# A change to a kernel

A Trainium2 kernel in raw Bass. Each change is traced through the code before it is run; then its result is given, and at the end why.

## The inputs

From the reference program:

~~~python
D_MODEL = 1024
BATCH = 1
SEQ = 512
DEPTH = 2
CHUNK = 64
Q_BLOCK = 128
EPS = 1e-6
NEG_INF = -1e30
MLA_HEADS = 8
QK_NOPE = 64
QK_ROPE = 32
V_HEAD = 64
Q_LORA = 256
KV_LORA = 128
ROPE_THETA = 10000.0
MLA_WIDTH = MLA_HEADS * V_HEAD
POOL_WINDOWS = (2, 4, 8, 16)
POOL_GROUPS = 4
POOL_GROUP_DIM = 64
POOL_WIDTH = POOL_GROUPS * POOL_GROUP_DIM
POOL_MAX_WIN = 16
SGU_BLOCK = 128
SGU_GROUPS = 4
SGU_GROUP_DIM = 64
SGU_WIDTH = SGU_GROUPS * SGU_GROUP_DIM
CONV_K = 3
CONV_WIDTH = 256
N_BRANCH = 4
D_FF = ((8 * D_MODEL + 3 * 256 - 1) // (3 * 256)) * 256
IN_SIZES = (Q_LORA, KV_LORA, QK_ROPE, POOL_WIDTH, SGU_WIDTH, SGU_WIDTH,
            CONV_WIDTH, CONV_WIDTH, CONV_WIDTH, N_BRANCH * D_MODEL)
IN_WIDTH = sum(IN_SIZES)
N_A = DEPTH // 2
N_B = DEPTH - N_A
LEFT_CHUNKS = 8
BAND = (LEFT_CHUNKS + 1) * CHUNK
PAD = LEFT_CHUNKS * CHUNK
D_RNN = D_MODEL
LRU_BLOCKS = 8
LRU_BW = D_RNN // LRU_BLOCKS
CONV_W = 4
LRU_C = 8.0
N_HEADS = 16
HEAD_DIM = D_MODEL // N_HEADS
def setup_inputs(seed=0):
    out = dict(first_inputs(seed))
    for name, value in second_inputs(seed + 1).items():
        if name != "x":
            out[name + "_2"] = value
    return out
def setup_inputs(seed=0):
    import zlib
    import numpy as np
    out = dict(_drawn_inputs(seed))
    spreads = {}
    factors = {'g_cq': 6.738,
     'g_ckv': 4.102,
     'a_norm_2': 4.298,
     'a_conv_b_2': 3.94,
     'a_b_gate_2': 8.0,
     'kv_norm_2': 8.0,
     'k_norm_2': 8.0,
     'b_norm_2': 8.0,
     'b_q_norm_2': 8.0,
     'b_rel_bias_2': 8.0}
    for name, (base, spread) in spreads.items():
        noise = np.random.default_rng([zlib.crc32(name.encode()), seed]).standard_normal(out[name].shape)
        drawn = base * np.exp(spread * noise) if base else spread * noise
        out[name] = __import__('jax').numpy.asarray(drawn.astype(out[name].dtype))
    for name, factor in factors.items():
        out[name] = (out[name] * factor).astype(out[name].dtype)
    return out
~~~

## The kernel

This version passes the check below. Parts that the changes do not touch are left out, as marked.

~~~python
import concourse.bass as bass
from concourse import mybir
from contextlib import ExitStack
F32 = mybir.dt.float32
F32R = mybir.dt.float32r
ALU = mybir.AluOpType
ACT = mybir.ActivationFunctionType
AX = mybir.AxisListType
P = 128
S = 512
D = 1024
DT = D // P
# ... lines 13 to 19 left out
HS = S // 2
S1_, S2_, S4_, S3_ = range(4)
COPY_G, COPY_R1, COPY_V, COPY_R2 = range(4)
BANK_Q, BANK_G, BANK_V, BANK_R = 4, 5, 6, 7
WSLOTS = 4
AHEAD = 2
L1 = 2
H1, NOPE, ROPE, VH = 8, 64, 32, 64
QK = NOPE + ROPE
FT = 22
CHUNKS = (8, 8, 6)
U_IN, U_SLOTS, U_YA, U_OUT = 18, 6 * H1 - 1, DT // 2, DT
U_FFN = 2 * FT + DT * len(CHUNKS)
U_LAYER = U_IN + U_SLOTS + U_YA + U_OUT + U_FFN
QK0, UV1 = 14, 17
S_OUTS, S_PARTS = tuple(8 * h + h // 2 for h in range(H1)), tuple(2 * h + h // 2 for h in range(H1))
N_OUT1, N_PART = 2 + 4 + S_OUTS[-1] + 7 + DT, 1 + S_PARTS[-1] + 2 + U_YA
# ... lines 37 to 43 stand in the diff
U_SECOND = U_AIN + U_AGATE + U_AOUT + U_MLP + U_K + U_V + U_Q + U_O + U_MLP
NU = L1 * U_LAYER + U_SECOND
B2 = L1 * U_LAYER
_names = []
for _l in range(L1):
# ... lines 49 to 58 left out
for _n, _t, _pe in [x for l in range(L1) for x in ((f"pre_mix{l}", 8, l > 0), (f"cq{l}", 2, False), (f"ckv{l}", 1, False),
# ... lines 60 to 68 left out
for _n, _t, _v in [x for l in range(L1) for x in ((f"pre_mix{l}", 8, 0), (f"cq{l}", 2, 0), (f"ckv{l}", 1, 1), (f"pool{l}", 2, 0),
                                                 (f"sgu{l}", 2, 1), (f"conv{l}", 2, 1), (f"att{l}", H1 // 2, 0),
                                                 (f"pre_ffn{l}", 8, 0), (f"ffn{l}", FT, 1))] + [
# ... lines 72 to 77 left out
def build(nc, xT, w_all, vecs, cossin, win_fix, pool_w, sgu_wT, sgu_b, sgu_g, bias2, outT):
# ... lines 79 to 87 left out
    KB = 1024
# ... lines 89 to 133 left out
    fa = at("fa", [P, 2, S], F32, o3 + 16 * KB)
# ... lines 135 to 137 left out
    T_hi = at("T_hi", [P, 4, 4, HS], F32R, o1)
    T_raw = at("T_raw", [P, 4, 4, HS], F32, o1 + 16 * KB)
    T_lo = at("T_lo", [P, 4, 4, HS], F32R, o1 + 16 * KB)
# ... lines 141 to 170 left out
    with ctx:
        ps = ctx.enter_context(nc.psum_tensor("ps", [P, 8, S], F32))
        def sem(n):
            return ctx.enter_context(nc.semaphore(n))
        w_loaded = [sem(f"w_loaded{i}") for i in range(WSLOTS)]
        w_hi_ready, w_lo_ready, w_used, unit_out = sem("w_hi_ready"), sem("w_lo_ready"), sem("w_used"), sem("unit_out")
        w_lo_half = sem("w_lo_half")
        consts_loaded, consts_made = sem("consts_loaded"), sem("consts_made")
        x_loaded = [sem(f"x_loaded{k}") for k in range(DT)]
        tables_loaded = sem("tables_loaded")
        layer_loaded = sem("layer_loaded")
        x_done = sem("x_done")
        sqp_ready, sq_pooled = sem("sqp_ready"), sem("sq_pooled")
        g_lin = sem("g_lin")
        gelu_in, cq_root = sem("gelu_in"), sem("cq_root")
        sq_ready, sq_added, ssum_ready, std_ready = sem("sq_ready"), sem("sq_added"), sem("ssum_ready"), sem("std_ready")
        src_ready = sem("src_ready")
        hi_ready = sem("hi_ready")
        lo_ready = sem("lo_ready")
        chain = sem("chain")
        a_chain = sem("a_chain")
        part_mm, out_free = sem("part_mm"), sem("out_free")
        br_mm, br_act, br_vec = sem("br_mm"), sem("br_act"), sem("br_vec")
        s_ready, max_ready, exp_done, s_free = sem("s_ready"), sem("max_ready"), sem("exp_done"), sem("s_free")
        p_ready, t_done, pt_a, pt_v, pv_done = sem("p_ready"), sem("t_done"), sem("pt_a"), sem("pt_v"), sem("pv_done")
        sig_done = sem("sig_done")
        merged, merged_hi, merged_lo = sem("merged"), sem("merged_hi"), sem("merged_lo")
        f_lin, f_act = sem("f_lin"), sem("f_act")
        lru_act, lru_vec = sem("lru_act"), sem("lru_vec")
        lru_mm, lru_sig, lru_tanh, lru_exp = sem("lru_mm"), sem("lru_sig"), sem("lru_tanh"), sem("lru_exp")
        rec_tap, lru_sq = sem("rec_tap"), sem("lru_sq")
        lru_sum, lru_root, gelu_done = sem("lru_sum"), sem("lru_root"), sem("gelu_done")
        eps_ready = sem("eps_ready")
        post_inv, post_turned = sem("post_inv"), sem("post_turned")
        hn_sq, hn_mm, hn_mean, hn_root, hn_inv, hn_row, hn_turned, hn_done = (
            sem("hn_sq"), sem("hn_mm"), sem("hn_mean"), sem("hn_root"), sem("hn_inv"), sem("hn_row"), sem("hn_turned"), sem("hn_done"))
        inv_wide = sem("inv_wide")
# ... lines 208 to 214 stand in the diff
        def v(name, k=0, n=1):
            return V[:, VCOL[name] + k:VCOL[name] + k + n]
        def f(ap):
            return ap.bitcast(F32)
        def score(j, lo, hi):
# ... lines 220 to 264 left out
        UAO = B2 + DT + U_AGATE + DT
# ... lines 266 to 269 left out
        U_GELU = tuple(B2 + i for i in (9, 10, 12, 13, 14, 15, 16, 17))
        UM0 = UAO + U_AOUT
        UK = UM0 + U_MLP
        UVV = UK + U_K
        UQ = UVV + U_V
# ... lines 275 to 281 stand in the diff
            return w_loaded[c % WSLOTS], (u - (c % WSLOTS)) * (16 // WSLOTS) + 16
        def sums_of(t, w, o, n=1):
# ... lines 284 to 297 stand in the diff
            eng.dma_start(V[:], vecs).then_inc(consts_loaded, 16)
            eng.dma_start(w_raw[:, 0, :], w_all[0]).then_inc(w_loaded[0], 16)
            for k in range(DT):
                eng.dma_start(X[:, k, :], xT[k * P:(k + 1) * P, :]).then_inc(x_loaded[k], 16)
            for s in range(1, WSLOTS):
                eng.dma_start(w_raw[:, s, :], w_all[s]).then_inc(w_loaded[s], 16)
            eng.dma_start(CS[:], cossin).then_inc(tables_loaded, 16)
            eng.dma_start(winfix[:], win_fix).then_inc(tables_loaded, 16)
            with eng.Fori(1, NU // WSLOTS) as i:
                for s in range(WSLOTS):
                    eng.wait_ge(w_used, i * WSLOTS + (s - WSLOTS + 1))
                    eng.dma_start(w_raw[:, s, :], w_all[bass.ds(i * WSLOTS + s, 1)].rearrange("o p n -> (o p) n")).then_inc(w_loaded[s], 16)
            for k in range(DT):
                eng.wait_ge(x_done, XDONE["mlp1"] + k + 1)
                eng.dma_start(outT[k * P:(k + 1) * P, :], X[:, k, :]).then_inc(stored, 16)
            eng.wait_ge(stored, 16 * DT)
        @block.gpsimd
        def _(eng):
            made = [0]
            def make(ins):
                made[0] += 1
                ins.then_inc(consts_made, 1)
                eng.wait_ge(consts_made, made[0])
            make(eng.memset(ident[:], 0.0))
            make(eng.affine_select(out=ident[:], in_=ident[:], compare_op=ALU.not_equal, fill=1.0, base=0,
                                   pattern=[[-1, P]], channel_multiplier=1))
            make(eng.memset(ones[:], 1.0))
            make(eng.memset(ones64[:], 0.0))
            make(eng.memset(ones64[0:64, 0:64], 1.0))
            make(eng.memset(ones64[64:128, 64:128], 1.0))
            for rows, value, lo in ((Qh[96:128, :], 1.0, 0), (Kh[96:128, :], NEG, 64)):
                make(eng.memset(rows, value))
                make(eng.affine_select(out=rows, in_=rows, compare_op=ALU.is_ge, fill=0.0, base=-lo,
                                       pattern=[[1, S]], channel_multiplier=-P))
                make(eng.affine_select(out=rows, in_=rows, compare_op=ALU.is_ge, fill=0.0, base=lo + 63,
                                       pattern=[[-1, S]], channel_multiplier=P))
            def low(u, s):
                eng.wait_ge(w_hi_ready, u + 1)
                nc.gpsimd.tensor_tensor(w_lo[:, s, 0:UNIT // 2], w_raw[:, s, 0:UNIT // 2], f(w_hi[:, s, 0:UNIT // 2]),
                                        ALU.subtract).then_inc(w_lo_half, 1)
                nc.gpsimd.tensor_tensor(w_lo[:, s, UNIT // 2:UNIT], w_raw[:, s, UNIT // 2:UNIT], f(w_hi[:, s, UNIT // 2:UNIT]),
                                        ALU.subtract).then_inc(w_lo_ready, 1)
            def lows(a, b):
                first, last = -(-a // WSLOTS), b // WSLOTS
                for u in range(a, first * WSLOTS):
                    low(u, u % WSLOTS)
                with eng.Fori(first, last) as i:
                    for s in range(WSLOTS):
                        low(i * WSLOTS + s, s)
                for u in range(last * WSLOTS, b):
                    low(u, u % WSLOTS)
            def pooled(name):
                n, b, pb, t, on_pe = NORMS[name]
                eng.wait_ge(std_ready, n)
                for k in range(t - 1):
                    eng.wait_ge(sqp_ready, pb + k + 1)
                    if k == 0:
                        i = nc.gpsimd.tensor_copy(ACC[:], SQ[:, k % 2, :])
                    else:
                        eng.wait_ge(sq_pooled, pb + k)
                        i = nc.gpsimd.tensor_tensor(ACC[:], ACC[:], SQ[:, k % 2, :], ALU.add)
                    i.then_inc(sq_pooled, 1)
                eng.wait_ge(sq_pooled, pb + t - 1)
                eng.sem_inc(sq_pooled, 1)
            def low_pair(n, U0, i, w):
                u, q, c = pair_unit(U0, i, w), pair_at(n, i, w), U0 + 4 + 4 * w
                s2, s1 = c % WSLOTS, (c + 1) % WSLOTS
                eng.wait_ge(w_hi_ready, u + 2)
                eng.wait_ge(st_sum, q * 4 + 3)
                nc.gpsimd.tensor_tensor(w_lo[:, s1, S:UNIT], w_raw[:, s1, S:UNIT], f(w_hi[:, s1, S:UNIT]), ALU.subtract).then_inc(w_lo_half, 1)
                eng.wait_ge(st_sum, q * 4 + 4)
                nc.gpsimd.tensor_tensor(w_lo[:, s2, S:UNIT], w_raw[:, s2, S:UNIT], f(w_hi[:, s2, S:UNIT]), ALU.subtract).then_inc(w_lo_half, 1)
                nc.gpsimd.tensor_tensor(w_lo[:, s1, 0:S], w_raw[:, s1, 0:S], f(w_hi[:, s1, 0:S]), ALU.subtract).then_inc(w_lo_ready, 1)
                for m, o in enumerate((S1_, S2_, S4_, S3_)):
                    if m < 3:
                        eng.wait_ge(st_hi, q * 3 + (m + 1))
# ... lines 374 to 390 stand in the diff
                        window(i, w)
                for w in range(2):
                    window(QUARTERS - 1, w)
                for u in range(U0 + 60, U0 + U_MLP):
                    low(u, u % WSLOTS)
            at = 0
            for name, u0 in DOUBLE:
# ... lines 398 to 404 stand in the diff
            low(UO + 1, 1)
            def widened(h):
                eng.wait_ge(inv_ready, h + 1)
                if h >= 2:
                    eng.wait_ge(t_done, 2 * H1 + h - 1)
# ... lines 410 to 412 left out
            widened(1)
            for h in range(H2):
                if h + 2 < H2:
                    widened(h + 2)
                eng.wait_ge(hi_ready, SPLIT["att2"] + h + 1)
# ... lines 418 to 424 stand in the diff
            def split_weights(u, c):
                if isinstance(u, int) and u >= NU:
                    return
                act.wait_ge(w_loaded[c % WSLOTS], (u - (c % WSLOTS)) * (16 // WSLOTS) + 16)
                nc.scalar.activation(w_hi[:, c % WSLOTS, :], w_raw[:, c % WSLOTS, :], ACT.Copy).then_inc(w_hi_ready, 1)
            def tick(u, c=None):
                split_weights(u + AHEAD, (u if c is None else c) + AHEAD)
# ... lines 432 to 486 left out
            def attention(g0, heads):
# ... lines 488 to 491 left out
                for g in range(g0, g0 + heads):
                    h = g - g0
                    if h in (3, 6):
                        tick(UO + (h > 3))
# ... lines 496 to 555 left out
            for l in range(L1):
# ... lines 557 to 631 left out
                def ffn(size, off, u0, i, ticked=0, last=False, amid=()):
                    for j in range(size):
# ... lines 634 to 639 left out
                        nc.scalar.activation(fb[:, j % 2, :], fa[:, j % 2, :], ACT.Silu).then_inc(f_act, 1)
                        if j < len(amid):
                            tick(amid[j])
                        act.wait_ge(src_ready, e + (1 + SRC[f"ffn{l}"] - l * FT))
# ... lines 644 to 751 left out
            def tokens_split(n, k):
                nc.scalar.activation(T_raw[:, 0:3:2, k, :], X[:, k, :].rearrange("p (h c) -> p h c", c=HS), ACT.Copy,
                                     scale=v(f"mlp{n}", k)).then_inc(t_raw, 1)
# ... lines 755 to 759 left out
            def mlp(n, U0):
                x_tile(f"mlp{n}", "b_out" if n else "a_out")(DT - 1)
                tick(U0)
                norm_root(f"mlp{n}", D)
                def hi_second(i, w):
                    u, c = pair_unit(U0, i, w), U0
                    act.wait_ge(*loads(u, c))
                    nc.scalar.activation(w_hi[:, c % WSLOTS, S:UNIT], w_raw[:, c % WSLOTS, S:UNIT], ACT.Copy).then_inc(w_hi_ready, 1)
                def hi_unit(i, w, j):
                    split_weights(pair_unit(U0, i, w, j), U0 + j)
                def hi_sum(i, w, o, m=1):
                    act.wait_ge(st_sum, pair_at(n, i, w) * 4 + (o + m))
                    nc.scalar.activation(E_hi[:, w % 2, o:o + m, :], sums_of(E_raw, w, o, m), ACT.Copy).then_inc(st_hi, 1)
                def copied(i, w, which):
                    q, u = pair_at(n, i, w), pair_unit(U0, i, w)
                    if which == COPY_G:
                        if not isinstance(q, int) or q:
# ... lines 777 to 781 left out
                        act.wait_ge(st_mm, q * 4 + (1 if which == COPY_V else 2))
                    b = {COPY_G: BANK_G, COPY_V: BANK_V}.get(which, BANK_R)
                    nc.scalar.activation(cp[:, which, :], ps[:, b, 0:HS], ACT.Copy).then_inc(st_copy, 1)
                def squared(i, w, a):
                    act.wait_ge(st_lin, pair_at(n, i, w) * 2 + (a + 1))
# ... lines 787 to 794 stand in the diff
                def window(i, w, last=False):
                    hi_unit(i, w, 3)
                    copied(i, w, COPY_G)
                    copied(i, w, COPY_R1)
                    copied(i, w, COPY_V)
                    if last:
                        hi_unit(i, w, 4)
                        hi_unit(i, w, 5)
                    else:
                        hi_second(i, w + 1)
                        hi_unit(i, w, 5)
                        hi_sum(i, w + 1, S1_)
                        hi_sum(i, w + 1, S2_)
                    copied(i, w, COPY_R2)
                    if not last:
                        hi_sum(i, w + 1, S4_, 2)
                    squared(i, w, 0)
                    if not last:
                        hi_unit(i, w, 6)
                    squared(i, w, 1)
                def hi_tokens(*ts):
# ... lines 816 to 840 stand in the diff
                        window(i, w)
                window(QUARTERS - 1, 0)
                window(QUARTERS - 1, 1, True)
                split_weights(U0 + 62, U0 + 62)
                for k in range(7):
                    if n == 0:
                        x_tile("kv_norm", "mlp0")(k)
                    if k in (1, 3, 5):
                        split_weights(U0 + 63 + k // 2, U0 + 63 + k // 2)
            mlp(0, UM0)
# ... lines 851 to 898 left out
            for k in range(DT):
                if k >= 2:
                    tick(UO + k)
# ... lines 902 to 905 left out
            mlp(1, UM1)
        @block.tensor
        def _(pe):
# ... lines 909 to 913 left out
            def unit(u, c, out, xh, xl, tiles, free, ready=None, squares=None, step=1, made=lo_ready, by_half=False):
                pe.wait_ge(w_lo_half if by_half else w_lo_ready, u + 1)
                if free is not None:
                    pe.wait_ge(unit_out, free)
                s = c % WSLOTS
                for k in range(tiles):
                    if squares:
                        squares(k)
                    if ready is not None:
                        pe.wait_ge(made, ready + (step * (k + 1)))
                    if by_half and k == tiles // 2:
                        pe.wait_ge(w_lo_ready, u + 1)
                    m = three(out, w_hi[:, s, k * P:(k + 1) * P], w_lo[:, s, k * P:(k + 1) * P], xh(k), xl(k), k == 0, k == tiles - 1)
                m.then_inc(w_used, 1)
# ... lines 928 to 937 left out
            def in_pairs(u0, xh, xl, made, ready):
# ... lines 939 to 941 left out
                for k in range(DT):
                    pe.wait_ge(made, ready + k + 1)
                    first = product(u0, k, xh, xl)
                    second = product(u0 + 1, k, xh, xl)
                    if k == DT - 1:
                        first.then_inc(w_used, 1)
# ... lines 948 to 972 left out
            def join_late(u0, n, xh, xl, ready, wide=5, late=1):
                last = u0 + n - 1
                pe.wait_ge(w_lo_ready, last)
                pe.wait_ge(unit_out, last - 4)
                for k in range(wide):
# ... lines 978 to 980 left out
                    if k == late:
                        pe.wait_ge(w_lo_ready, last + 1)
                        pe.wait_ge(unit_out, last - 3)
# ... lines 984 to 993 left out
            Hh, Hl = (lambda k: H_hi[:, k, :]), (lambda k: H_lo[:, k, :])
# ... lines 995 to 1084 left out
            def o_tile(k):
                s = UO % WSLOTS
                if k == 0:
                    pe.wait_ge(w_lo_ready, UO + 1)
# ... lines 1089 to 1178 left out
            for l in range(L1):
# ... lines 1180 to 1192 left out
                gemm(w0 + 7, 3, Hh, Hl)
# ... lines 1194 to 1199 left out
                gemm(w0 + 10, 2, Hh, Hl)
# ... lines 1201 to 1207 left out
                gemm(w0 + 12, 1, Hh, Hl)
# ... lines 1209 to 1214 left out
                gemm(w0 + 13, 1, Hh, Hl)
                pe.wait_ge(lo_ready, SPLIT[f"pool{l}"] + 2)
                project(l, w0 + QK0, 0, 1)
                gemm(w0 + a_unit(14), 2, Hh, Hl)
# ... lines 1219 to 1235 left out
                together(U["ffn"], 4, Hh, Hl, SPLIT[f"pre_ffn{l}"], f"pre_ffn{l}")
                def ffn(size, u0, i, e, first=0):
                    for j in range(first, 2 * size):
                        u = u0 + j if i is None else i * 24 + (u0 + j)
                        unit(u, u0 + j, ps[:, (u0 + j) % 4, :], Hh, Hl, 8, u - 3, by_half=0 < first == j)
# ... lines 1241 to 1248 left out
            together(B2, 4, Hh, Hl, SPLIT["a_norm"], "a_norm")
            def rec_unit(k):
                unit(U_REC[k], U_REC[k], ps[:, (B2 + k) % 4, :], Hh, Hl, 8, B2 + k - 3, by_half=k == 4)
            def gelu_unit(n):
# ... lines 1253 to 1256 left out
                unit(U_GELU[n], U_GELU[n], ps[:, n % 4, :], Hh, Hl, 8, None)
# ... lines 1258 to 1289 left out
            def tokens(t):
                return (lambda k: T_hi[:, t, k, :]), (lambda k: T_lo[:, t, k, :])
# ... lines 1292 to 1294 left out
            def mlp(n, U0):
# ... lines 1296 to 1298 left out
                def sum_part(w, o):
                    return E_hi[:, w % 2, o, :], sums_of(E_lo, w, o)[:, 0, :]
                def down(c, a, b, y0, start=True, stop=True):
                    wh, wl = slot_part(c, a)
                    for k in range(4):
# ... lines 1304 to 1310 stand in the diff
                    def half_down(d):
                        j = 2 + d // 2
                        if d == 0:
                            pe.wait_ge(unit_out, u)
                            if w % 2 == 0:
# ... lines 1316 to 1328 stand in the diff
                        pe.wait_ge(st_lin, q * 2)
# ... lines 1330 to 1363 stand in the diff
                window(QUARTERS - 1, 0)
                window(QUARTERS - 1, 1, last=True)
                u, q = U0 + 56, pair_at(n, QUARTERS - 1, 1)
                pe.wait_ge(unit_out, u)
                pe.wait_ge(w_lo_half, u + 3)
                down(u + 2, 0, 0, 0, stop=False)
                pe.wait_ge(w_lo_ready, u + 3)
                down(u + 2, 1, 1, 0, stop=False).then_inc(w_used, 1)
                pe.wait_ge(lo_ready, SPLIT[f"mlp{n}"] + 32)
                for c, banks in ((u + 3, (2, 3)), (u + 4, (BANK_Q, BANK_G)), (u + 5, (0, 1))):
# ... lines 1374 to 1376 left out
                    down(c, 0, banks[0], 4, start=c < u + 5).then_inc(d_mm, 1)
                    pe.wait_ge(w_lo_ready, c + 1)
                    down(c, 1, banks[1], 4, start=c < u + 5).then_inc(w_used, 1)
                unit(u + 6, u + 6, ps[:, 2, :], Yh, Yl, 8, u + 3)
                unit(u + 7, u + 7, ps[:, 3, :], Yh, Yl, 8, u + 4)
            mlp(0, UM0)
# ... lines 1383 to 1406 left out
            unit(UK, UK, ps[:, UK % 4, :], Hh, Hl, 8, UK - 1, SPLIT["kv_norm"])
# ... lines 1408 to 1413 left out
            for t in range(1, 8):
                if t >= 4:
                    pe.wait_ge(hn_sq, t - 3)
                unit(UK + t, UK + t, ps[:, t % 4, :], Hh, Hl, 8, UK + t - 3 if t < 4 else None, squares=between(t))
            for half in range(2):
                for q in range(4):
# ... lines 1420 to 1426 left out
                    for k in range(2):
# ... lines 1428 to 1434 left out
                        for i in range(4):
                            t = slice(i * P, (i + 1) * P)
                            first, last = q == 0 and k == 0, q == 3 and k == 1
                            o = ps[:, V_BANK[half][i], :]
                            MM(o, H_hi[:, 2 * q + k, t], wh, start=first, stop=False)
                            MM(o, H_hi[:, 2 * q + k, t], wl, start=False, stop=False)
                            m = MM(o, H_lo[:, 2 * q + k, t], wh, start=False, stop=last)
                    m.then_inc(w_used, 1)
            for t in range(8):
# ... lines 1444 to 1449 left out
                unit(UQ + t, UQ + t, ps[:, 4 + t % 2, :], Hh, Hl, 8, None, SPLIT["b_norm"] if t == 0 else None, squares=between(8 + t))
# ... lines 1451 to 1460 left out
            gemm(UO + 1, DT - 1, Yh, Yl)
            mlp(1, UM1)
        @block.vector
        def _(dve):
# ... lines 1465 to 1485 left out
            def lo_gain(split, k, src, gain, hi, lo):
                dve.wait_ge(hi_ready, SPLIT[split] + k + 1)
                VE.scalar_tensor_tensor(lo, src, gain, f(hi), ALU.mult, ALU.subtract).then_inc(lo_ready, 1)
# ... lines 1489 to 1644 left out
            def attended(l):
                def low(m):
                    dve.wait_ge(merged_hi, l * DT + m + 1)
                    VE.tensor_tensor(M_lo[:, m, :], XS[:, m % 2, :], f(M_hi[:, m, :]), ALU.subtract).then_inc(merged_lo, 1)
# ... lines 1649 to 1663 left out
            def lo_of(split, k, dst, src, hi):
                dve.wait_ge(hi_ready, SPLIT[split] + k + 1)
                VE.tensor_tensor(dst, src, f(hi), ALU.subtract).then_inc(lo_ready, 1)
                dve.wait_ge(lo_ready, SPLIT[split] + k + 1)
            dve.wait_ge(consts_loaded, 16)
            for l in range(L1):
# ... lines 1670 to 1765 left out
                def ffn(size, u0, i, off, lk, last=False):
# ... lines 1767 to 1769 left out
                    for j in range(size):
                        dve.wait_ge(w_used, at_(u0 + 2 * j + 1))
                        VE.tensor_tensor(fa[:, j % 2, :], ps[:, (u0 + 2 * j) % 4, :], RS[:], ALU.mult).then_inc(f_lin, 1)
                        dve.wait_ge(f_lin, e_(l * FT + off + j + 1))
                        dve.sem_inc(unit_out, 1)
                        dve.wait_ge(w_used, at_(u0 + 2 * j + 2))
                        dve.wait_ge(f_act, e_(l * FT + off + j + 1))
# ... lines 1777 to 1782 left out
                        VE.tensor_tensor(Y_lo[:, j, :], XS[:, j % 2, :], f(Y_hi[:, j, :]), ALU.subtract).then_inc(lo_ready, 1)
# ... lines 1784 to 1812 left out
                post_norm(2 * l + 1, f"post_ffn{l}", *(("a_norm", "a_norm") if l == L1 - 1 else (f"pre_mix{l + 1}", f"pre_mix{l + 1}")))
# ... lines 1814 to 1912 left out
            def token_sums(n, k):
                g1, g2 = v(f"mlp{n}", k), v(f"mlp{n}", k + 4)
                early_, late = X[:, k + 4, 0:HS], X[:, k + 4, HS:S]
                dve.wait_ge(t_raw, 4 * n + k + 1)
                link(VE.scalar_tensor_tensor(T_raw[:, 0, k, :], X[:, k, HS:S], g1, T_raw[:, 0, k, :], ALU.mult, ALU.subtract))
                VE.scalar_tensor_tensor(T_raw[:, 2, k, :], late, g2, T_raw[:, 2, k, :], ALU.mult, ALU.subtract)
                link(VE.scalar_tensor_tensor(T_raw[:, 1, k, :], late, g2, T_raw[:, 0, k, :], ALU.mult, ALU.subtract))
                i = VE.scalar_tensor_tensor(T_raw[:, 3, k, :], early_, g2, T_raw[:, 1, k, :], ALU.mult, ALU.subtract)
                if k == 3:
                    i.then_inc(t_sum, 1)
            for k in range(8):
# ... lines 1924 to 1937 stand in the diff
                    VE.tensor_tensor(XS[:, j % 2, :], fb[:, 0, :], fb[:, 0, :], ALU.mult).then_inc(src_ready, 1)
                    dve.wait_ge(src_ready, SRC[f"mlp{n}"] + j + 1)
                    dve.wait_ge(hi_ready, k0)
                    VE.tensor_tensor(Y_lo[:, j, :], XS[:, j % 2, :], f(Y_hi[:, j, :]), ALU.subtract).then_inc(lo_ready, 1)
                    dve.wait_ge(lo_ready, k0)
                def weight_sum(i, w, o):
                    q, c = pair_at(n, i, w), U0
                    second, first = c % WSLOTS, (c + 1) % WSLOTS
                    a21, a22 = w_raw[:, second, None, 0:S], w_raw[:, second, None, S:UNIT]
                    a11, a12 = w_raw[:, first, None, 0:S], w_raw[:, first, None, S:UNIT]
                    s1, s2 = sums_of(E_raw, w, S1_), sums_of(E_raw, w, S2_)
                    if o == S1_:
                        if not isinstance(q, int) or q >= 2:
                            dve.wait_ge(st_mm, q * 4 - 4)
                        dve.wait_ge(*loads(pair_unit(U0, i, w), c))
                        x = VE.tensor_tensor(s1, a21, a22, ALU.add)
                    elif o == S2_:
                        dve.wait_ge(*loads(pair_unit(U0, i, w, 1), c + 1))
                        dve.wait_ge(st_sum, q * 4 + 1)
                        x = VE.tensor_tensor(s2, s1, a11, ALU.subtract)
                    elif o == S4_:
                        dve.wait_ge(st_sum, q * 4 + 2)
                        x = VE.tensor_tensor(sums_of(E_raw, w, S4_), a12, s2, ALU.subtract)
                    else:
                        x = VE.tensor_tensor(sums_of(E_raw, w, S3_), a11, a21, ALU.subtract)
                    x.then_inc(st_sum, 1)
                def c11(i, w):
                    dve.wait_ge(st_copy, pair_at(n, i, w) * 4 + 2)
                    VE.tensor_tensor(fa[:, 0, 0:HS], ps[:, BANK_Q, 0:HS], cp[:, COPY_R1, :], ALU.add).then_inc(st_c, 1)
                def c12(i, w):
# ... lines 1968 to 1970 left out
                    VE.tensor_tensor(fa[:, 0, HS:S], ps[:, BANK_V, 0:HS], cp[:, COPY_R2, :], ALU.add).then_inc(st_c, 1)
                def c2(i, w):
                    dve.wait_ge(st_mm, pair_at(n, i, w) * 4 + 4)
                    VE.tensor_tensor(fa[:, 1, HS:S], ps[:, BANK_R, 0:HS], cp[:, COPY_V, :], ALU.add).then_inc(unit_out, 1)
                    VE.tensor_tensor(fa[:, 1, 0:HS], ps[:, BANK_R, 0:HS], cp[:, COPY_G, :], ALU.add).then_inc(unit_out, 1)
                def linear(i, w, a, downs=1):
                    if a:
                        dve.wait_ge(unit_out, pair_unit(U0, i, w, 2 + downs))
                    else:
                        dve.wait_ge(st_c, pair_at(n, i, w) * 2 + 2)
                    VE.scalar_tensor_tensor(fb[:, a, :], fa[:, a, :], 0.0, RS[:], ALU.max, ALU.mult).then_inc(st_lin, 1)
                def low(i, w, a):
                    k = up_tile(w, 1 - a)
                    dve.wait_ge(hi_ready, i * 8 + (SPLIT[f"mlp{n}"] + 4 + 2 * w + a + 1))
                    VE.tensor_tensor(Y_lo[:, k, :], XS[:, a, :], f(Y_hi[:, k, :]), ALU.subtract).then_inc(lo_ready, 1)
                def down(i, w, d):
                    m = 4 * (w % 2) + d
                    if d % 2:
                        dve.wait_ge(w_used, pair_unit(U0, i, w, 2 + d // 2) + 1)
# ... lines 1990 to 2038 stand in the diff
                window(QUARTERS - 1, 0)
                window(QUARTERS - 1, 1, last=True)
                for m, b in enumerate((2, 3, BANK_Q, BANK_G, 0, 1, 2, 3)):
                    if m < 6 and m % 2 == 0:
                        dve.wait_ge(d_mm, down_half(n, QUARTERS - 1, 1, 0) + m // 2)
                    else:
                        dve.wait_ge(w_used, U0 + (60 + m // 2 if m < 6 else 57 + m))
# ... lines 2046 to 2052 left out
            mlp(0, UM0)
# ... lines 2054 to 2093 left out
            for q in range(4):
                hs = slice(4 * q, 4 * q + 4)
                link(VE.tensor_tensor(rel_bias[:, hs, :], rel_bias[:, hs, :], far[:, hs, None].to_broadcast([P, 4, 2 * P]), ALU.subtract))
# ... lines 2097 to 2121 left out
            head(15)
            inverse(0)
            maxima(2)
            attention(H2)
            for k in range(8):
# ... lines 2127 to 2134 stand in the diff
    def blocks(w, rows, cols):
        return [w[r * P:(r + 1) * P][:, c] for r, c in zip(rows, cols)]
    def cols(c):
        return slice(c, c + P)
    K8 = range(DT)
    units = []
    def unit(parts):
        u = np.zeros((P, UNIT), np.float32)
        at = 0
        for b in parts:
            u[:, at:at + b.shape[1]] = b
            at += b.shape[1]
        units.append(u)
# ... lines 2148 to 2150 left out
    for l in range(L1):
# ... lines 2152 to 2191 left out
    def mlp(l):
        up, down = inp["w_up_2"][l], inp["w_down_2"][l]
        def downs(e, ms):
            for m in ms:
                unit(column(down, cols(m * P), range(4 * e, 4 * e + 4)) + column(down, cols((m + 1) * P), range(4 * e, 4 * e + 4)))
        for j in range(4):
            unit(column(up, cols(j * P)))
        for e in range(1, STAGES):
            for h in range(2):
                for j in range(2):
                    unit(column(up, cols((4 * e + 2 * h + j) * P)))
                downs(e - 1, (4 * h, 4 * h + 2)[:1 if e == STAGES - 1 and h else 2])
        downs(STAGES - 1, (0, 2, 4))
        for m in (6, 7):
            unit(column(down, cols(m * P), range(4 * STAGES - 8, 4 * STAGES)))
# ... lines 2207 to 2222 left out
    for l in range(L1):
# ... lines 2224 to 2243 left out
    pool_w = inp["pool_w"].reshape(L1, 2, P, 64).transpose(0, 2, 1, 3)
    sgu_wT = inp["sgu_w"].transpose(0, 3, 1, 2)
    sgu_b = np.repeat(inp["sgu_b"].reshape(L1, 2, 2, P), 64, axis=2).transpose(0, 2, 1, 3)
# ... lines 2247 to 2262 left out
~~~

## The check

Each version is built for the chip and then run in the instruction-level simulator with its race detector on. The run must end, and the outputs must be finite and agree with the reference within bounds. A version can fail by a data race, a semaphore race, a deadlock, NaN or inf, wrong values, a read of memory that it has not written, or a refusal by the build. The simulator fills memory that was never written with NaN and refuses most reads of bytes that still belong to an earlier tile.

## Change 1, to the kernel above

~~~diff
--- before.py
+++ after.py
@@ -37,7 +37,10 @@
 H2, HD2 = 16, 64
 QUARTERS = 4
 STAGES = 2 * QUARTERS
-PAIRS = 2 * (STAGES - 1)
+PLAIN = 2
+WINDOWS = 2 * (STAGES - 1)
+PAIRS = WINDOWS - PLAIN
+UPS = 4 + 2 * PLAIN
 U_AIN, U_AGATE, U_AOUT = 16, 2, DT
 U_MLP = QUARTERS * 2 * DT
 U_K, U_V, U_Q, U_O = DT, 8, DT, DT
@@ -208,7 +211,7 @@
         inv_ready, scaled_done = sem("inv_ready"), sem("scaled_done")
         bias_loaded = sem("bias_loaded")
         stored = sem("stored")
-        t_raw, t_sum, t_hi, t_lo_v, t_lo_g = sem("t_raw"), sem("t_sum"), sem("t_hi"), sem("t_lo_v"), sem("t_lo_g")
+        t_raw, t_sum, t_hi, t_lo_v = sem("t_raw"), sem("t_sum"), sem("t_hi"), sem("t_lo_v")
         st_sum, st_hi, st_lo = sem("st_sum"), sem("st_hi"), sem("st_lo")
         st_mm, st_copy, st_c, st_lin = sem("st_mm"), sem("st_copy"), sem("st_c"), sem("st_lin")
         d_mm, d_out = sem("d_mm"), sem("d_out")
@@ -275,7 +278,7 @@
         UO = UQ + U_Q
         UM1 = UO + U_O
         def pair_at(n, i, w):
-            return i * 4 + (PAIRS * n + w)
+            return i * 4 + (PAIRS * n + w - PLAIN)
         def pair_unit(U0, i, w, j=0):
             return i * 16 + (U0 + 4 + 4 * w + j)
         def loads(u, c):
@@ -284,14 +287,18 @@
             if w % 2 == 0:
                 return t[0][:, o:o + n, :]
             return t[1 + o // 2][:, o % 2:o % 2 + n, :]
+        def up_unit(U0, j):
+            return U0 + j if j < 4 else U0 + 4 * (j // 2) - 4 + j % 2
+        def up_bank(U0, j):
+            return (U0 + j) % 4 if j < 4 else (BANK_Q, BANK_G)[j % 2]
         def up_tile(w, j):
             return 4 * ((1 + w // 2) % 2) + 2 * (w % 2) + j
         def down_tile(w, j):
             return 4 * ((w // 2) % 2) + j
         def down_half(n, i, w, d):
-            return i * 8 + ((2 * PAIRS + 1) * n + 2 * w + d // 2 + 1)
+            return i * 8 + ((2 * WINDOWS + 1) * n + 2 * w + d // 2 + 1)
         def half_out(n, i, w, d):
-            return i * 8 + ((2 * PAIRS - 2) * n + 2 * w + d // 2 + 1)
+            return i * 8 + ((2 * WINDOWS - 2) * n + 2 * w + d // 2 + 1)
         block = ctx.enter_context(nc.Block())
         @block.sync
         def _(eng):
@@ -374,17 +381,11 @@
                     nc.gpsimd.tensor_tensor(sums_of(E_lo, w, o), sums_of(E_raw, w, o), f(E_hi[:, w % 2, o:o + 1, :]),
                                             ALU.subtract).then_inc(st_lo if m else w_lo_ready, 1)
             def low_mlp(n, U0):
-                def low_tokens(t):
-                    eng.wait_ge(t_hi, 4 * n + t + 2)
-                    nc.gpsimd.tensor_tensor(T_lo[:, t, :, :], T_raw[:, t, :, :], f(T_hi[:, t, :, :]), ALU.subtract).then_inc(t_lo_g, 1)
                 def window(i, w):
                     low_pair(n, U0, i, w)
-                    if isinstance(i, int) and i == 0 and w == 0:
-                        low_tokens(2)
                     for j in (2, 3):
                         low(pair_unit(U0, i, w, j), (U0 + j) % WSLOTS)
-                low_tokens(1)
-                for w in range(4):
+                for w in range(PLAIN, 4):
                     window(0, w)
                 with eng.Fori(1, QUARTERS - 1) as i:
                     for w in range(4):
@@ -398,7 +399,7 @@
                 lows(at, u0 + 4)
                 pooled(name)
                 at = u0 + 4
-            lows(at, UM0 + 4)
+            lows(at, UM0 + 4 + 4 * PLAIN)
             low_mlp(0, UM0)
             lows(UK, UO)
             low(UO, 0)
@@ -418,7 +419,7 @@
                 nc.gpsimd.tensor_tensor(of_tiles(Y_lo, h // 2, h), scaled2(h), f(of_tiles(Y_hi, h // 2, h)), ALU.subtract).then_inc(lo_ready, 1)
                 if h in (4, 7):
                     low(UO + 2 + (h > 4), 2 + (h > 4))
-            lows(UO + 4, UM1 + 4)
+            lows(UO + 4, UM1 + 4 + 4 * PLAIN)
             low_mlp(1, UM1)
         @block.scalar
         def _(act):
@@ -787,8 +788,8 @@
                     nc.scalar.activation(XS[:, a, :], fb[:, a, :], ACT.Square).then_inc(src_ready, 1)
                     nc.scalar.activation(Y_hi[:, up_tile(w, 1 - a), :], fb[:, a, :], ACT.Square).then_inc(hi_ready, 1)
                 def relu(j):
-                    act.wait_ge(w_used, U0 + j + 1)
-                    nc.scalar.activation(fa[:, j % 2, :], ps[:, (U0 + j) % 4, :], ACT.Relu).then_inc(f_act, 1)
+                    act.wait_ge(w_used, up_unit(U0, j) + 1)
+                    nc.scalar.activation(fa[:, j % 2, :], ps[:, up_bank(U0, j), :], ACT.Relu).then_inc(f_act, 1)
                 def up_hi(j):
                     act.wait_ge(src_ready, SRC[f"mlp{n}"] + j + 1)
                     nc.scalar.activation(Y_hi[:, j, :], XS[:, j % 2, :], ACT.Copy).then_inc(hi_ready, 1)
@@ -816,25 +817,29 @@
                     act.wait_ge(t_sum, n + 1)
                     for t in ts:
                         nc.scalar.activation(T_hi[:, t, :, :], T_raw[:, t, :, :], ACT.Copy).then_inc(t_hi, 1)
-                relu(0)
-                tick(U0 + 1)
-                hi_tokens(3, 0)
-                relu(1)
-                up_hi(0)
-                hi_second(0, 0)
-                hi_unit(0, 0, 1)
-                hi_sum(0, 0, S1_)
-                hi_sum(0, 0, S2_)
+                for j in range(6):
+                    if j:
+                        tick(up_unit(U0, j))
+                    relu(j)
+                    up_hi(j)
+                tick(U0 + 6)
+                hi_tokens(3)
+                tick(U0 + 7)
+                hi_tokens(0)
+                tick(U0 + 8)
                 hi_tokens(1)
-                hi_sum(0, 0, S4_, 2)
-                up_hi(1)
-                relu(2)
-                hi_unit(0, 0, 2)
-                up_hi(2)
+                relu(6)
+                up_hi(6)
+                hi_second(0, PLAIN)
                 hi_tokens(2)
-                relu(3)
-                up_hi(3)
-                for w in range(4):
+                relu(7)
+                up_hi(7)
+                hi_unit(0, PLAIN, 1)
+                hi_sum(0, PLAIN, S1_)
+                hi_sum(0, PLAIN, S2_)
+                hi_sum(0, PLAIN, S4_, 2)
+                hi_unit(0, PLAIN, 2)
+                for w in range(PLAIN, 4):
                     window(0, w)
                 with act.Fori(1, QUARTERS - 1) as i:
                     for w in range(4):
@@ -1304,7 +1309,7 @@
                         r = slice(k * P, (k + 1) * P)
                         m = three(ps[:, b, :], wh[:, r], wl[:, r], Y_hi[:, y0 + k, :], Y_lo[:, y0 + k, :], start and k == 0, stop and k == 3)
                     return m
-                def window(i, w, first=False, last=False):
+                def window(i, w, plain=False, first=False, last=False):
                     u, q = pair_unit(U0, i, w), pair_at(n, i, w)
                     c, y0 = U0, down_tile(w, 0)
                     later = not isinstance(q, int) or q > 0
@@ -1316,13 +1321,21 @@
                                 pe.wait_ge(lo_ready, i * 8 + (SPLIT[f"mlp{n}"] + 4 + 2 * w))
                         pe.wait_ge(w_lo_ready if d % 2 else w_lo_half, u + j + 1)
                         down(c + j, d % 2, d, y0).then_inc(w_used if d % 2 else d_mm, 1)
+                    if plain:
+                        for j in range(2):
+                            unit(u + j, c + j, ps[:, (BANK_Q, BANK_G)[j], :], Hh, Hl, 8, u - 2 if w else None)
+                        for d in range(4):
+                            half_down(d)
+                        return
                     pe.wait_ge(w_lo_half, u + 1)
+                    if first:
+                        pe.wait_ge(unit_out, u - 2)
                     if later:
                         pe.wait_ge(st_c, q * 2)
                     half_product(BANK_Q, *slot_part(c + 1, 1), *half_of_h(4, 0))
                     pe.wait_ge(w_lo_half, u + 2)
                     if first:
-                        pe.wait_ge(t_lo_v, 2 * n + 1)
+                        pe.wait_ge(t_lo_v, 4 * n + 1)
                     half_product(BANK_G, *slot_part(c, 1), *tokens(3)).then_inc(w_used, 1)
                     pe.wait_ge(w_lo_ready, u + 1)
                     if later:
@@ -1330,34 +1343,34 @@
                     half_product(BANK_R, *slot_part(c + 1, 0), *half_of_h(0, 0)).then_inc(w_used, 1)
                     pe.wait_ge(w_lo_ready, u + 2)
                     if first:
-                        pe.wait_ge(t_lo_v, 2 * n + 2)
+                        pe.wait_ge(t_lo_v, 4 * n + 2)
                     half_product(BANK_V, *sum_part(w, S1_), *tokens(0)).then_inc(st_mm, 1)
-                    if not (first or last):
+                    if not last:
                         half_down(0)
                     pe.wait_ge(st_lo, q * 3 + 1)
                     pe.wait_ge(st_copy, q * 4 + 2)
                     if first:
-                        pe.wait_ge(t_lo_g, 2 * n + 1)
+                        pe.wait_ge(t_lo_v, 4 * n + 3)
                     half_product(BANK_R, *sum_part(w, S2_), *tokens(1), fresh=False).then_inc(st_mm, 1)
                     pe.wait_ge(st_lo, q * 3 + 2)
                     pe.wait_ge(st_copy, q * 4 + 3)
                     half_product(BANK_V, *sum_part(w, S4_), *half_of_h(4, 1), fresh=False).then_inc(st_mm, 1)
-                    if not (first or last):
+                    if not last:
                         half_down(1)
                     pe.wait_ge(st_lo, q * 3 + 3)
                     pe.wait_ge(st_copy, q * 4 + 4)
                     if first:
-                        pe.wait_ge(t_lo_g, 2 * n + 2)
+                        pe.wait_ge(t_lo_v, 4 * n + 4)
                     half_product(BANK_R, *sum_part(w, S3_), *tokens(2), fresh=False).then_inc(st_mm, 1)
                     if not last:
-                        for d in range(0 if first else 2, 4):
-                            half_down(d)
+                        half_down(2)
+                        half_down(3)
                 for j in range(4):
                     unit(U0 + j, U0 + j, ps[:, (U0 + j) % 4, :], Hh, Hl, 8, U0 + j - 3, None if j else SPLIT[f"mlp_in{n}"])
                     if j == 0:
                         norm(f"mlp{n}")
                 for w in range(4):
-                    window(0, w, first=w == 0)
+                    window(0, w, plain=w < PLAIN, first=w == PLAIN)
                 with pe.Fori(1, QUARTERS - 1) as i:
                     for w in range(4):
                         window(i, w)
@@ -1924,14 +1937,12 @@
                 add_to_x(UAO + k, k, "a_out")
                 add_squares("mlp0", k)
                 x_lo("mlp_in0", "mlp0", k)
-                if k in (4, 5):
-                    token_sums(0, k - 4)
             def mlp(n, U0):
                 def low_tokens(t, h):
                     dve.wait_ge(t_hi, 4 * n + h)
                     VE.tensor_tensor(T_lo[:, t, :, :], T_raw[:, t, :, :], f(T_hi[:, t, :, :]), ALU.subtract).then_inc(t_lo_v, 1)
                 def up(j):
-                    dve.wait_ge(f_act, L1 * FT + 4 * n + j + 1)
+                    dve.wait_ge(f_act, L1 * FT + UPS * n + j + 1)
                     dve.sem_inc(unit_out, 1)
                     k0 = SPLIT[f"mlp{n}"] + j + 1
                     link(VE.tensor_tensor(fb[:, 0, :], fa[:, j % 2, :], RS[:], ALU.mult))
@@ -1990,49 +2001,64 @@
                     else:
                         dve.wait_ge(d_mm, down_half(n, i, w, d))
                     VE.tensor_tensor(X[:, m, :], X[:, m, :], ps[:, d, :], ALU.add).then_inc(unit_out if d % 2 else d_out, 1)
-                def window(i, w, first=False, last=False):
+                def downs_end(i, w):
+                    dve.wait_ge(d_out, half_out(n, i, w, 0))
+                    down(i, w, 2)
+                    down(i, w, 3)
+                    dve.wait_ge(d_out, half_out(n, i, w, 2))
+                    dve.wait_ge(unit_out, pair_unit(U0, i, w, 4))
+                def window(i, w, last=False):
                     c11(i, w)
                     if not last:
                         weight_sum(i, w + 1, S1_)
                         weight_sum(i, w + 1, S2_)
-                        if not first:
-                            down(i, w, 0)
+                        down(i, w, 0)
                         weight_sum(i, w + 1, S4_)
                         weight_sum(i, w + 1, S3_)
                     c12(i, w)
                     linear(i, w, 0)
-                    if not (first or last):
+                    if not last:
                         down(i, w, 1)
                     low(i, w, 0)
                     c2(i, w)
-                    linear(i, w, 1, 0 if first or last else 1)
+                    linear(i, w, 1, 0 if last else 1)
                     if last:
                         low(i, w, 1)
                         return
-                    if first:
-                        down(i, w, 0)
-                        down(i, w, 1)
                     dve.wait_ge(d_out, half_out(n, i, w, 0))
                     down(i, w, 2)
                     low(i, w, 1)
                     down(i, w, 3)
                     dve.wait_ge(d_out, half_out(n, i, w, 2))
                     dve.wait_ge(unit_out, pair_unit(U0, i, w, 4))
-                token_sums(n, 2)
-                token_sums(n, 3)
                 link(root(f"mlp{n}", RS[:]))
                 up(0)
-                for o in (S1_, S2_):
-                    weight_sum(0, 0, o)
-                low_tokens(3, 1)
-                for o in (S4_, S3_):
-                    weight_sum(0, 0, o)
-                low_tokens(0, 2)
+                token_sums(n, 0)
                 up(1)
+                token_sums(n, 1)
                 up(2)
                 up(3)
-                for w in range(4):
-                    window(0, w, first=w == 0)
+                token_sums(n, 2)
+                up(4)
+                token_sums(n, 3)
+                up(5)
+                down(0, 0, 0)
+                down(0, 0, 1)
+                low_tokens(3, 1)
+                downs_end(0, 0)
+                low_tokens(0, 2)
+                up(6)
+                weight_sum(0, PLAIN, S1_)
+                low_tokens(1, 3)
+                up(7)
+                for o in (S2_, S4_, S3_):
+                    weight_sum(0, PLAIN, o)
+                down(0, 1, 0)
+                down(0, 1, 1)
+                low_tokens(2, 4)
+                downs_end(0, 1)
+                for w in range(PLAIN, 4):
+                    window(0, w)
                 with dve.Fori(1, QUARTERS - 1) as i:
                     for w in range(4):
                         window(i, w)
@@ -2127,8 +2153,6 @@
                 add_to_x(UO + k, k, "b_out")
                 add_squares("mlp1", k)
                 x_lo("mlp_in1", "mlp1", k)
-                if k in (4, 5):
-                    token_sums(1, k - 4)
             mlp(1, UM1)
 def lay_out(inp):
     import numpy as np
~~~

### Trace

1. Hunks in order.
- Constants: `PLAIN = 2`, `WINDOWS = 14`, `PAIRS = 12`, `UPS = 8`.
- `t_lo_g` goes.
- `pair_at` shifts by `-PLAIN`. New `up_unit` and `up_bank` (banks 4 and 5 for j >= 4). `down_half` and `half_out` use `WINDOWS`.
- GpSimd: `low_tokens` removed; `low_mlp` starts at window 2; `lows` runs to `UM0 + 12` and `UM1 + 12`.
- ScalarE: `relu` uses the new unit and bank; the prologue handles j = 0..7, ticks, token parts, then window 2's first units.
- TensorE: `plain` windows 0 and 1; `t_lo_v` waits become 4n+1..4n+4; half_down schedule changed; new `unit_out` wait.
- VectorE: `token_sums` moved into `mlp`; all four `low_tokens` are here; `downs_end` added; eight `up` calls.
- The two `token_sums` calls in the X loops go.

2. Constants. `WINDOWS` = 2*(8-1) = 14, the old `PAIRS`, so `2 * WINDOWS + 1` = 29 and `2 * WINDOWS - 2` = 26 as before. `pair_at(0,0,2)` = 0, `pair_at(0,3,1)` = 12+1-2 = 11, `pair_at(1,0,2)` = 12. The pairs run 0..23 without a gap.

3. Weight units. `lay_out` puts four up units at U0..U0+3, then per window, the last apart, two ups and two downs. `up_unit`: j=4 gives U0+4, j=5 U0+5, j=6 U0+8, j=7 U0+9, matching. Window 1 owns U0+8..U0+11, window 2 U0+12..U0+15. U_LAYER = 18+47+4+8+68 = 145, B2 = 290, UAO = 308, UM0 = 316, so U0 is a multiple of 4 and U0+11 sits in slot 3. UM1 = 316+64+32 = 412, likewise.

4. Banks. Plain ups write banks 4 and 5; `relu` reads them after `w_used` reaches `up_unit + 1`. At w=1 the `free` wait is u-2 = U0+6. Increments of `unit_out`: up(0..3) give U0+4, up(4), up(5) give U0+6. Both banks were read by then. The first pair's `unit_out, u - 2` = U0+10 comes after up(6) and up(7): U0+6, two odd downs to U0+8, two ups to U0+10. This closes for windows 1 and 2. For w=0 the wait is None; the earlier users of banks 4 and 5 are partly in left-out lines.

5. Tokens. `t_hi` increments in the order 3, 0, 1, 2; `low_tokens(3,1)`, `(0,2)`, `(1,3)`, `(2,4)` wait accordingly, and TensorE reads tokens 3, 0, 1, 2 at 4n+1..4n+4. `T_lo` shares `T_raw`'s address, and VectorE subtracts in place at equal shapes after `T_hi` was made. `token_sums(n,3)` precedes `down(0, 0, 0)`, so X still holds the old values. Closed.

6. `f_act`. Eight `relu` increments per mlp match `UPS * n + j + 1`. Does relu(j) overwrite `fa[j % 2]` too early? `up_hi(j)` waits on `src_ready`, incremented after VectorE read `fa`, and it stands before the next relu. Closed.

7. ScalarE's weight splitting, unit by unit. `tick(u)` calls `split_weights(u + AHEAD)`, AHEAD = 2. Before `mlp(1)`, `tick(UO + k)` for k=2..7 ends at UM1+1. In `mlp`:
- `tick(U0)`: U0+2.
- loop j=1..5, `up_unit` = U0+1..U0+5: U0+3..U0+7.
- `tick(U0 + 6)`, `tick(U0 + 7)`, `tick(U0 + 8)`: U0+8, U0+9, U0+10.
- `hi_second(0, PLAIN)`: `pair_unit(U0,0,2)` = U0+12.
- `hi_unit(0, PLAIN, 1)`: U0+13; `hi_unit(0, PLAIN, 2)`: U0+14.
- `window(0, 2)` opens with `hi_unit(i, w, 3)`: U0+15.

Who splits U0+11? The old order did so in `window(0, 1)` through `hi_unit(0, 1, 3)` = U0+4+4+3. That window is no longer run on ScalarE, and the list jumps from U0+10 to U0+12. No printed call names U0+11.

8. Consequence on GpSimd. `lows(at, UM0 + 4 + 4 * PLAIN)` ends with `low(U0+11)`, which waits `w_hi_ready, u + 1` = U0+12. After U0+10's split the count is U0+11; `hi_second(0, 2)` brings it to U0+12. So the wait passes on the increment for another unit.
`low(U0+11)` then reads `w_raw[:, 3]` and `w_hi[:, 3]`. `w_hi` slot 3 still holds U0+7. `w_raw` slot 3 is written by the DMA for U0+11, which increments `w_loaded[3]`.

9. Does anything order that DMA with the read? GpSimd's `low` has no `w_loaded` wait; it relied on ScalarE's wait inside `split_weights(U0+11)`, now absent. `hi_second` waits only `w_loaded[0]` for U0+12. VectorE's `weight_sum` waits only for U0+12 and U0+13, slots 0 and 1. The sync engine issues U0+11 before U0+12, but the Trainium skill's DMA page says DMAs through the same queue are not ordered in completion and that the completion semaphore is the ordering available. So the write of `w_raw` slot 3 and GpSimd's read are unordered: a data race.

10. Does a stop come earlier? `hi_second` needs U0+12 loaded, hence `w_used` >= U0+9, given by unit U0+8; relu(6) needs the same. Nothing there depends on U0+11, so the race is reached.

11. Later effects. The down product of U0+11 uses U0+7's high part. The low part is then taken against that stale high part; in exact terms hi+lo nearly restores the weights, but `lo` loses its small size and the dropped lo*lo term grows. `w_hi_ready` stays one short, then two after `mlp(1)`: total NU-2. The last `low(NU-1)` waits for NU, which never arrives, so even with a tolerated race the run would not end.

12. Remaining place: half_down in the plain windows. d=0 waits `unit_out, u` (U0+4, U0+8) and `lo_ready` at SPLIT+4, matching up(0..3). `d_mm` and `d_out` each gain two per window, as `down_half` and `half_out` expect.

13. Weighing. The omitted split of U0+11 is certain. Its first effect is the unordered access to `w_raw` slot 3 in `mlp0`; the starved `w_hi_ready` wait comes later, as a hang. The forecast is a data race, with a hang as the second candidate.

Verdict before the run: it fails with a data race (chance of passing: 3 in 100).

### Result

The version deadlocked.

~~~text
DeadlockException: Deadlock detected!
simulate(): machine quiescent with 26 timeline(s) still parked — deadlock:
  core 0 I-15385: parked on SemWait { wait: SyncWait { sync_type: semaphore, id: 178, ant_name: Some("inv_wide"), wait_mode: sem_ge_imm, wait_value: Some(1), wait_reg: None }, receive_overhead_ns: 29 }
  core 0 I-22122: parked on SemWait { wait: SyncWait { sync_type: semaphore, id: 146, ant_name: Some("t_done"), wait_mode: sem_ge_imm, wait_value: Some(17), wait_reg: None }, receive_overhead_ns: 7 }
  core 0 I-23104: parked on SemWait { wait: SyncWait { sync_type: semaphore, id: 106, ant_name: Some("w_used"), wait_mode: sem_ge_reg, wait_value: None, wait_reg: Some("SP_tmp_150") }, receive_overhead_ns: 0 }
  core 0 I-3583: parked on SemWait { wait: SyncWait { sync_type: semaphore, id: 146, ant_name: Some("t_done"), wait_mode: sem_ge_imm, wait_value: Some(17), wait_reg: None }, receive_overhead_ns: 8 }
[cut]
~~~

## Trying a fix

Step 7 found the missing split of `U0+11`. `w_hi_ready` likely stops at 405, where `low(UO + 1, 1)` needs 406, before `widened`. Hence likely `inv_wide` 1, `t_done` 17 and SP's `w_used` park; the message is cut. One `tick(U0 + 9)` before `hi_second` serves both mlps.

~~~diff
--- before.py
+++ after.py
@@ -831,4 +831,5 @@
                 relu(6)
                 up_hi(6)
+                tick(U0 + 9)
                 hi_second(0, PLAIN)
                 hi_tokens(2)
~~~

`tick(U0 + 9)` splits `U0+11` between `U0+10` and `U0+12`, so every count matches its unit again. Its load needs `w_used` at `U0+8`, and `relu(6)` has already waited for `U0+9`, so no new cycle arises. The slot's old readers are finished by then. The remaining risk is a second fault in `mlp1` or in the bank and buffer handovers of left-out lines, which the hang hid. Chance of passing: 85 in 100.

The patched version passed the check.

The run confirms that the one missing split was the fault and that no second one was hidden behind it in `mlp1`; the patched version was not run on a chip. The patch cures the fault. It gives up no part of the change, and both `mlp(0, UM0)` and `mlp(1, UM1)` get it from the shared body. The links through `inv_wide` and `t_done` rest on left-out lines, as the try's "likely" says.

## Why change 1 failed

`w_hi_ready` counts splits and does not name units, so GpSimd's wait for `u + 1` stands for unit `u` only if every unit up to and including `u` is split once, in order. Before the change, ScalarE's `window(0, 1)` split the unit through `hi_unit(i, w, 3)`.

The short count is survivable while ScalarE runs `AHEAD = 2` units in front. In the second attention it has split up to UO+1, and its next split is `tick(UO)` at head 3. GpSimd needs that split before it comes to `widened`, on which the heads likely depend, and so the cycle closes. By the code's counts a chip would hang too (not run).

The trace in hindsight. Step 7 found the missing split, but steps 11 and 13 placed its consequence wrongly. Step 11 let `w_hi_ready` lag until "The last `low(NU-1)` waits for NU", assuming that ScalarE could always run on. `low(UO + 1, 1)` stands before `widened(1)`, and ScalarE's next split waits at head 3. Comparing the two there gives the deadlock inside the second attention, so "two after `mlp(1)`" is never reached.

Step 9 made the unordered read of `w_raw` slot 3 the first failure. The message shows a deadlock, and its printed part names no race, so the checker's view of that pair is not shown. Step 9 also took too little from the Trainium skill's DMA page. That page does name a load's own completion semaphore as the ordering to use, but it adds that each engine's increment lands only after every earlier write from that SDMA engine. Both loads cover 128 partitions on one queue, so U0+12's full count may already cover U0+11's data, and a real hazard on a chip is not established (not run). The patched version does not depend on this, because `tick(U0 + 9)` waits for that load first.

To carry over. When a change replaces a loop of windows with a hand-written prologue, list every weight unit that each engine handles; if one is skipped, carry the short semaphore count forward to the first place where the producer's lead depends on the waiting engine.
